# A change to a kernel

A Trainium2 kernel in raw Bass. Each change is traced through the code before it is run; then its result is given, and at the end why.

## The inputs

From the reference program:

~~~python
D_MODEL = 1024
BATCH = 1
SEQ = 1024
DEPTH = 1
HEAD_DIM = 64
N_HEADS = 8
N_KV_HEADS = 2
GQA_GROUP = N_HEADS // N_KV_HEADS
ATTN_WIDTH = N_HEADS * HEAD_DIM
KV_WIDTH = N_KV_HEADS * HEAD_DIM
POOL_WIDTH = D_MODEL // 2
POOL_WINDOWS = (2, 4, 8, 16)
N_POOL_GROUPS = len(POOL_WINDOWS)
POOL_GROUP_DIM = POOL_WIDTH // N_POOL_GROUPS
MAX_POOL_WINDOW = max(POOL_WINDOWS)
IN_WIDTH = ATTN_WIDTH + 2 * KV_WIDTH + POOL_WIDTH
MIX_WIDTH = ATTN_WIDTH + POOL_WIDTH
WINDOW = 128
BLOCK = 128
ROT_DIM = HEAD_DIM // 4
ROPE_THETA = 500000.0
D_FF = 4 * D_MODEL
N_MOD = 6
EPS = 1e-6
MAX_START = 1024
kernel_name = "hybrid_swa_sink_pool_adaln_block"
_drawn_inputs = setup_inputs
def setup_inputs(seed: int = 0) -> dict:
    key = jax.random.key(seed)
    ks = jax.random.split(key, 20)
    f32 = jnp.float32
    nrm = lambda k, shape, s: jax.random.normal(k, shape, f32) * s
    x = nrm(ks[0], (BATCH, SEQ, D_MODEL), 1.0)
    c = nrm(ks[1], (BATCH, D_MODEL), 1.0)
    start = jax.random.randint(ks[2], (BATCH, 1), 0, MAX_START, dtype=jnp.int32)
    positions = (start + jnp.arange(SEQ, dtype=jnp.int32)[None, :]).astype(jnp.int32)
    return {
        "x": x,
        "c": c,
        "positions": positions,
        "w_ada": nrm(ks[3], (DEPTH, D_MODEL, N_MOD * D_MODEL), 0.5 * D_MODEL ** -0.5),
        "b_ada": nrm(ks[4], (DEPTH, N_MOD * D_MODEL), 0.01),
        "norm1_g": 1.0 + nrm(ks[5], (DEPTH, D_MODEL), 0.05),
        "w_in": nrm(ks[6], (DEPTH, D_MODEL, IN_WIDTH), D_MODEL ** -0.5),
        "q_norm_g": 1.0 + nrm(ks[7], (DEPTH, HEAD_DIM), 0.05),
        "k_norm_g": 1.0 + nrm(ks[8], (DEPTH, HEAD_DIM), 0.05),
        "attn_sinks": nrm(ks[9], (DEPTH, N_HEADS), 0.5),
        "pool_w": nrm(ks[10], (DEPTH, N_POOL_GROUPS, POOL_GROUP_DIM, POOL_GROUP_DIM), POOL_GROUP_DIM ** -0.5),
        "pool_scale": 1.0 + nrm(ks[11], (DEPTH, POOL_WIDTH), 0.1),
        "w_o": nrm(ks[12], (DEPTH, MIX_WIDTH, D_MODEL), MIX_WIDTH ** -0.5),
        "norm2_g": 1.0 + nrm(ks[13], (DEPTH, D_MODEL), 0.05),
        "w_mlp_in": nrm(ks[14], (DEPTH, D_MODEL, D_FF), D_MODEL ** -0.5),
        "w_mlp_out": nrm(ks[15], (DEPTH, D_FF, D_MODEL), D_FF ** -0.5),
    }
def setup_inputs(seed=0):
    import zlib
    import numpy as np
    out = dict(_drawn_inputs(seed))
    spreads = {}
    factors = {'b_ada': 3.505,
     'norm1_g': 5.162,
     'q_norm_g': 8.0,
     'k_norm_g': 8.0,
     'attn_sinks': 200.0,
     'pool_scale': 2.726,
     'norm2_g': 7.256}
    for name, (base, spread) in spreads.items():
        noise = np.random.default_rng([zlib.crc32(name.encode()), seed]).standard_normal(out[name].shape)
        drawn = base * np.exp(spread * noise) if base else spread * noise
        out[name] = __import__('jax').numpy.asarray(drawn.astype(out[name].dtype))
    for name, factor in factors.items():
        out[name] = (out[name] * factor).astype(out[name].dtype)
    return out
~~~

## The kernel

This version passes the check below. Parts that the changes do not touch are left out, as marked.

~~~python
from contextlib import ExitStack
import concourse.bass as bass
import numpy as np
from concourse import mybir
P = 128
F32 = mybir.dt.float32
F32R = mybir.dt.float32r
BF16 = mybir.dt.bfloat16
I32 = mybir.dt.int32
ALU = mybir.AluOpType
ACT = mybir.ActivationFunctionType
AX_X = mybir.AxisListType.X
HEAD_DIM = 64
# ... lines 14 to 28 left out
def bcast(ap, axis, n):
    a = ap.unsqueeze(axis)
    shape = list(a.shape)
    shape[axis] = n
    return a.to_broadcast(shape)
def build(nc, x, c, positions, w_ada, b_ada, norm1_g, w_in, q_norm_g, k_norm_g, attn_sinks,
          pool_w, pool_scale, w_o, norm2_g, w_mlp_in, w_mlp_out, out):
    S, D = x.shape[1], x.shape[2]
    IN = w_in.shape[2]
    FF = w_mlp_in.shape[2]
    NH = attn_sinks.shape[1]
    PW = pool_scale.shape[1]
    AW = NH * HEAD_DIM
    KVW = (IN - AW - PW) // 2
    NKV = KVW // HEAD_DIM
    G = NH // NKV
    NP = pool_w.shape[1]
    NT = S // P
    KD = D // P
    NBLK = FF // FB
    NK = KD // 2
    HS = S // 2
    BAND = P + MAX_WINDOW
    NHD = NH + 2 * NKV
    QKV = AW + 2 * KVW
    SCALE = HEAD_DIM ** -0.5
# ... lines 55 to 62 left out
    with ExitStack() as ctx:
        def sem(name):
            return ctx.enter_context(nc.semaphore(name))
        def sb(name, shape, dt=F32):
            return ctx.enter_context(nc.sbuf_tensor(name, shape, dt))
        KB = 1024
        def over(name, shape, at, dt=F32):
            with ExitStack() as hold:
                if at:
                    hold.enter_context(nc.sbuf_tensor(name + "_below", [P, at // 4], F32))
                return hold.enter_context(nc.sbuf_tensor(name, shape, dt))
        ident = sb("ident", [P, P])
        ones = sb("ones", [P, P])
        small = sb("small", [P, 256])
        cols = sb("cols", [P, 72])
        a1, b1, a2, b2 = (small[:, 8 * j:8 * j + 8] for j in range(4))
        silu = small[:, 32:40]
        ctmp = small[:, 40:48]
        ssx = small[:, 48:56]
        rx = small[:, 56:64]
# ... lines 83 to 89 stand in the diff
        earg = small[:, 124:132]
        es = small[:, 132:140]
        den = small[:, 140:148]
# ... lines 93 to 98 stand in the diff
        acc = over("acc", [P, D], AT_ACC)
        with ExitStack() as mix_ctx:
            mix_ctx.enter_context(nc.sbuf_tensor("below_mix", [P, AT_R // 4], F32))
            def mb(name, shape, dt=F32):
                return mix_ctx.enter_context(nc.sbuf_tensor(name, shape, dt))
            wih = mb("w_in_hi", [P, KD, IN], F32R)
            wil = mb("w_in_lo", [P, KD, IN], F32R)
            xh = mb("xh", [P, 2, D])
            hTh = mb("hT_hi", [P, KD, P], F32R)
            hTl = mb("hT_lo", [P, KD, P], F32R)
            qkn = mb("qkn", [P, NHD, HEAD_DIM])
            squares = mb("squares", [P, D])
            qT = mb("qT", [P, NH, P], F32R)
            kT = mb("kT", [P, NKV, 2, 2, P], F32R)
            vv = mb("vv", [P, 4, NKV, 2, HEAD_DIM], F32R)
            pr = mb("probs", [P, NKV, G, 2 * P])
            pTh = mb("pT_hi", [P, NKV, 2, G, P], F32R)
# ... lines 116 to 122 left out
            gqk = mb("gqk", [P, 2, HEAD_DIM])
# ... lines 124 to 136 left out
        g2b = over("g2_rows", [P, D], AT_TOP)
# ... lines 138 to 153 left out
        yR = over("y_first", [P, 4, HS], AT_H + 32 * KB)
        yU = over("y_second", [P, 4, HS], AT_H + 40 * KB)
        xq = over("x2_quads", [P, 2, 4, HS], AT_H + 48 * KB)
        ytmp = over("y_temps", [P, 2, HS], AT_ACC)
# ... lines 158 to 160 left out
        psum = ctx.enter_context(nc.psum_tensor("psum", [P, 8, 512], F32))
        windows = psum[:, 1:3, 0:2 * BAND].rearrange("p b (g s) -> p b g s", s=BAND)
        def bank(j):
            return psum[:, j, :]
        def banks(j):
            return psum[:, j:j + 2, :].rearrange("p b n -> p (b n)")
# ... lines 167 to 177 left out
        place = {piece: n for n, piece in enumerate(stream)}
        assert EARLY % WIDE == RING and (len(stream) - EARLY) % RING == 0
# ... lines 180 to 186 stand in the diff
            if n < EARLY:
                return n % WIDE, n // WIDE + 1, n - WIDE
# ... lines 189 to 220 left out
        u_done, u_kept = sem("u_done"), sem("u_kept")
        band_done, pooled_kept, pout_done, pout_kept = sem("band_done"), sem("pooled_kept"), sem("pout_done"), sem("pout_kept")
# ... lines 223 to 229 stand in the diff
                                                       sem("den_ready"), sem("normed"))
        p_turned, pT_hi, pT_lo, pv_done, attn_kept = (sem("p_turned"), sem("pT_hi_ready"), sem("pT_lo_ready"),
# ... lines 232 to 251 left out
        step_done, tile_done = sem("step_done"), sem("tile_done")
        y_first, y_mixed = sem("y_first_kept"), sem("y_mixed")
        xq_in = [sem("xq_in0"), sem("xq_in1")]
        out_quad = [sem("out_quad0"), sem("out_quad1"), sem("out_quad2")]
        own = {e: sem(f"own_{e}") for e in ("act", "dve", "pool")}
# ... lines 257 to 262 stand in the diff
            return bank(7) if kv == 0 and i < NT - 2 else bank(0)
        def p_blocks(i, kv, blk=None):
# ... lines 265 to 270 stand in the diff
        HEAD_HI = ((0, "A11"), (0, "A12"), (0, "A21"), (0, "A22"), (1, "A11"), (1, "A21"), (1, "A12"), (1, "A22"))
        HEAD_SUMS = ((0, "C11"), (0, "C21"), (1, "C11"), (1, "C21"), "B12", (0, "C12"), (0, "C22"), (1, "C12"), (1, "C22"))
# ... lines 273 to 276 left out
        UP_NEXT = ("P1", "P5", "P6", "P2", "P7", "P4", "P3")
        MIX = ("U2", "U3", "C22", "C21", "C12", "S3", "S1", "S2", "S4")
        SQUARES = ("A22", "A12", "A21")
        W1_SUMS = ("S1", "S2", "S3", "S4")
        DOWN = ("P1", "P6", "P2", "P7", "P5", "P4", "P3")
        W2_LOADS = {"P1": ("B11",), "P6": ("B22", "B12", "B11"), "P2": ("B21",), "P7": (), "P5": ("B12", "B11"),
                    "P4": ("B11", "B21"), "P3": ("B22",)}
        STEPS = len(DOWN) * NBLK
        LAST = 4
        Y_STEPS = ([("U2", j) for j in range(4)] + [(n, j) for j in range(4) for n in ("Y11g", "Y11")]
                   + [("U3", j) for j in range(4)] + [(n, j) for j in range(4) for n in ("Y22s", "E", "Y22g", "Y22")]
# ... lines 288 to 332 left out
        def w2_summed_by(eng, n):
            if step_name(n) in ("P6", "P5", "P4", "P3"):
                eng.wait_ge(w2_summed, sum(step_name(m) in ("P6", "P5", "P4", "P3") for m in range(n + 1)))
# ... lines 336 to 341 left out
        class Chain:
            def __init__(self, eng, s, base=0):
                self.eng, self.s, self.n, self.base = eng, s, 0, base
            def step(self, ins):
                ins.then_inc(self.s, 1)
                self.n += 1
            def wait(self):
                self.eng.wait_ge(self.s, self.base + self.n)
# ... lines 350 to 405 left out
        def _(sp):
# ... lines 407 to 424 left out
            sp.dma_start(gqk[:, 0, :], q_norm_g.to_broadcast([P, HEAD_DIM])).then_inc(params_in, 16)
            sp.dma_start(gqk[:, 1, :], k_norm_g.to_broadcast([P, HEAD_DIM])).then_inc(params_in, 16)
            sp.dma_start(sink, attn_sinks.to_broadcast([P, NH])).then_inc(params_in, 16)
# ... lines 428 to 435 left out
            for n in range(place[("wo", 0)], len(stream)):
                kind, k = stream[n]
                if (kind, k) == ("wo", 4):
                    sp.wait_ge(kv_done, NT)
                    sp.dma_start(g1b[:, :], b_ada[:, G1 * D:G1 * D + D].to_broadcast([P, D])).then_inc(g1_in, 16)
# ... lines 441 to 454 left out
            def load_g2(k):
# ... lines 456 to 459 left out
                if k == KD:
                    sp.dma_start(g2in[:, :], b_ada[:, G2 * D:G2 * D + D].to_broadcast([P, D])).then_inc(g2_in, 16)
# ... lines 462 to 480 left out
            def load_step(n):
# ... lines 482 to 484 left out
                else:
                    sp.wait_ge(w1_lo if n < 2 else up_done, (7 * kept_count(NBLK - 2), 7 * kept_count(NBLK - 1), up_count(NBLK - 1, "P5"),
# ... lines 487 to 490 left out
                for j, quad in enumerate(W2_LOADS[name]):
                    i, h = int(quad[1]) - 1, int(quad[2]) - 1
                    sp.dma_start(raw2[s][:, 1 + j, :], w2[f, i, :, HS * h:HS * h + HS]).then_inc(raw2_in[s], 16)
            def load_x2(part, first, h):
                for j in range(4):
                    sp.dma_start(xq[:, part, j, :], x2_scr[first + j, :, HS * h:HS * h + HS]).then_inc(xq_in[part], 16)
            def store_out(part, first, h, name):
                for j in range(4):
                    sp.wait_ge(y_mixed, Y_COUNT[name, j])
                    sp.dma_start(out_rows[(first + j) * P:(first + j + 1) * P, HS * h:HS * h + HS],
                                 xq[:, part, j, :]).then_inc(out_quad[part], 16)
# ... lines 502 to 551 left out
            for j in range(4):
                sp.wait_ge(y_mixed, Y_COUNT["Y12", j])
                sp.dma_start(out_rows[j * P:(j + 1) * P, HS:D], yU[:, j, :]).then_inc(out_quad[2], 16)
# ... lines 555 to 558 left out
        def _(act):
            act.wait_ge(c_in, 16)
            nc.scalar.activation(ctmp, cin, ACT.Exp, scale=-1.0).then_inc(exp_c, 1)
# ... lines 562 to 565 left out
            def square_x(t):
# ... lines 567 to 569 left out
                nc.scalar.activation(junk, xh[:, t % 2, :], ACT.Square,
                                     accum_out=ssx[:, t:t + 1]).then_inc(x_squared, 1)
            def scale_x(t):
                act.wait_ge(x_root, t + 1)
                nc.scalar.activation(xh[:, t % 2, :], xh[:, t % 2, :], ACT.Copy,
                                     scale=rx[:, t:t + 1]).then_inc(x_scaled, 1)
# ... lines 576 to 616 left out
            def hi_pT(i, kv):
# ... lines 618 to 620 left out
                for blk in range(1 if i == 0 else 2):
                    nc.scalar.copy(pTh[:, kv, blk, :, :].rearrange("p h q -> p (h q)"), bank(4 + blk)).then_inc(pT_hi, 1)
# ... lines 623 to 630 left out
            def exps(i, kv):
                act.wait_ge(max_ready, 2 * i + kv + 1)
                w = P if i == 0 else 2 * P
# ... lines 634 to 640 stand in the diff
                if i >= 1:
                    act.wait_ge(scored, 2 * i)
                for e in range(2):
                    r = slice(64 * e, 64 * e + 64)
                    nc.scalar.copy(qT[r, :, :].rearrange("p (m e) q -> p m e q", e=2)[:, :, e, :],
                                   bank(1)[r, :].rearrange("p (m q) -> p m q", q=P))
                nc.scalar.copy(kT[:, :, 0, i % 2, :],
                               psum[:, 2, 0:NKV * P].rearrange("p (g n) -> p g n", g=NKV)).then_inc(qk_hi, 1)
            def keep_pout(i):
                act.wait_ge(pout_done, i + 1)
                nc.scalar.copy(slots[:, i, D - PW:D], bank(7)).then_inc(pout_kept, 1)
# ... lines 652 to 663 left out
            def keep_u(t):
# ... lines 665 to 667 left out
                nc.scalar.copy(usb[:, t % 2, :], bank(0)).then_inc(u_kept, 1)
            def square_q(t):
                act.wait_ge(q_done, t + 1)
                if t >= 1:
                    act.wait_ge(qk_sums, t)
                nc.scalar.activation(squares[:, 0:AW], bank(6), ACT.Square).then_inc(q_squared, 1)
            def square_kv(t):
# ... lines 675 to 677 left out
                nc.scalar.activation(squares[:, AW:AW + KVW], psum[:, 3, 0:KVW], ACT.Square).then_inc(kv_squared, 1)
            def hi_v(t):
                if t >= 4:
                    act.wait_ge(pv_done, 2 * (t - 2))
                nc.scalar.copy(vv[:, t % 4, :, 0, :],
                               psum[:, 3, KVW:2 * KVW].rearrange("p (g d) -> p g d", g=NKV)).then_inc(v_hi, 1)
# ... lines 684 to 743 left out
            def square_x2(i):
# ... lines 745 to 747 left out
                nc.scalar.activation(junk2, slots[:, i, :], ACT.Square,
                                     accum_out=ss2[:, i:i + 1]).then_inc(x2_squared, 1)
            def scale_x2(i):
                act.wait_ge(x2_root, i + 1)
                nc.scalar.activation(hx[:, :], slots[:, i, :], ACT.Copy, scale=r2[:, i:i + 1]).then_inc(x2_scaled, 1)
# ... lines 753 to 755 left out
            def make_h2_half(i):
                act.wait_ge(x2_turned, 2 * i + 2)
                for j in range(4):
                    k = NK + j
                    ins = nc.scalar.activation(h2F[:, i, 1, k, :], x2T_bank(i, 1)[:, j * P:(j + 1) * P], ACT.Identity,
                                               bias=b2[:, k:k + 1], scale=a2[:, k:k + 1])
# ... lines 762 to 776 left out
            def keep_head(b, c_):
# ... lines 778 to 784 left out
                nc.scalar.activation(act_quad(quad), bank(HEAD_BANK[b, c_]), ACT.Relu).then_inc(head_relu, 1)
# ... lines 786 to 844 left out
            def keep_first(b):
# ... lines 846 to 848 left out
                else:
                    act.wait_ge(up_mixed, mix_count(b - 1, "U3"))
                nc.scalar.copy(upt[:, 0, :], bank(4 * (b % 2))).then_inc(first_kept, 1)
            def keep_c11(b):
                act.wait_ge(up_done, up_count(b, "P2"))
                if b > HEAD:
                    act.wait_ge(c11_kept, kept_count(b - 1))
                nc.scalar.activation(upt[:, 1, :], bank(4 * (b % 2)), ACT.Relu).then_inc(c11_relu, 1)
# ... lines 857 to 870 left out
            def hi_step(n):
                raw2_landed(act, n)
                w2_summed_by(act, n)
                if n >= OPS2:
                    act.wait_ge(tile_done, 4 * (n - OPS2 + 1))
                else:
                    act.wait_ge(up_done, up_count(*((NBLK - 2, "P2"), (NBLK - 1, "P6"), (NBLK - 1, "P5"), (NBLK - 1, "P6"),
# ... lines 878 to 944 left out
            for n in range(5, STEPS):
                hi_step(n)
                if n == NBLK + 4:
                    for j in range(4):
                        act.wait_ge(tile_done, 4 * (NBLK - 1) + j + 1)
                        nc.scalar.copy(yR[:, j, :], bank(j)).then_inc(y_first, 1)
        @block.vector
        def _(dve):
# ... lines 953 to 957 left out
            own_d.wait()
            own_d.step(v.reciprocal(ctmp, ctmp))
            own_d.wait()
            own_d.step(v.tensor_tensor(silu, cin, ctmp, ALU.mult))
            own_d.wait()
            def add_piece(target_acc, piece, k, done):
                a = landed(dve, piece)
                if k == 0:
                    v.tensor_scalar(target_acc, a, silu[:, 0:1], None, ALU.mult).then_inc(done, 1)
                else:
                    v.scalar_tensor_tensor(out=target_acc, in0=a, scalar=silu[:, k:k + 1], in1=target_acc,
                                           op0=ALU.mult, op1=ALU.add).then_inc(done, 1)
            def angles():
# ... lines 971 to 977 left out
                own_d.wait()
                own_d.step(v.tensor_scalar(a1_, a0, float(1 / (2 * np.pi)), ROUND_MAGIC, ALU.mult, ALU.add))
                own_d.wait()
                own_d.step(v.tensor_scalar(a2_, a1_, -ROUND_MAGIC, None, ALU.add))
                own_d.wait()
                for part in (TWO_PI_1, TWO_PI_2, TWO_PI_3):
                    own_d.step(v.scalar_tensor_tensor(out=a0, in0=a2_, scalar=-part, in1=a0, op0=ALU.mult, op1=ALU.add))
                    own_d.wait()
                own_d.step(v.tensor_scalar(a0, a0, PI_LIMIT, -PI_LIMIT, ALU.min, ALU.max))
                own_d.wait()
                own_d.step(v.tensor_scalar(a3, a0, -1.0, None, ALU.mult))
                own_d.wait()
                own_d.step(v.tensor_tensor(a3, a3, a0, ALU.max))
                own_d.wait()
                v.tensor_scalar(a1_, a3, -1.0, float(np.pi / 2), ALU.mult, ALU.add).then_inc(angles_ready, 1)
            for n in range(2 * KD):
# ... lines 994 to 999 left out
                else:
                    a = landed(dve, ("sc1", KD - 1))
                    for h in range(2):
                        cut = slice(512 * h, 512 * h + 512)
                        v.scalar_tensor_tensor(out=acc_sc[:, cut], in0=a[:, cut], scalar=silu[:, KD - 1:KD],
                                               in1=acc_sc[:, cut], op0=ALU.mult, op1=ALU.add).then_inc(mod_summed, 1)
# ... lines 1006 to 1008 left out
                if n == KD + 2:
                    dve.wait_ge(rows_turned, 1)
                    v.tensor_copy(cols[:, :], psum[:, 4, 0:72]).then_inc(cols_ready, 1)
# ... lines 1012 to 1017 left out
            def scale_1(h):
# ... lines 1019 to 1021 left out
                own_d.wait()
                own_d.step(v.tensor_tensor(a1[:, c4], a1[:, c4],
                                           cols[:, 8 * SC1 + 4 * h:8 * SC1 + 4 * h + 4], ALU.add))
                own_d.wait()
                v.scalar_tensor_tensor(out=a1[:, c4], in0=a1[:, c4], scalar=1.0, in1=cols[:, 48 + 4 * h:52 + 4 * h],
                                       op0=ALU.add, op1=ALU.mult).then_inc(a1_ready, 1)
# ... lines 1028 to 1081 left out
            def maxes(i, kv):
# ... lines 1083 to 1088 left out
                elif kv == 0:
                    dve.wait_ge(mask_ready, 1)
                for h in range(G):
                    ins = v.tensor_tensor_reduce(out=pr[:, kv, h, 0:w], in0=banks(4)[:, 256 * h:256 * h + w],
                                                 in1=mask[:, m0:m0 + w], scale=1.0, scalar=-3e38, op0=ALU.add, op1=ALU.max,
# ... lines 1094 to 1101 stand in the diff
                g = slice(kv * G, kv * G + G)
                dve.wait_ge(exped, 2 * i + kv + 1)
                own_d.step(v.tensor_tensor(den[:, g], den[:, g], es[:, g], ALU.add))
                own_d.wait()
                if i >= 1:
                    dve.wait_ge(normed, 2 * (i - 1) + kv + 1)
                v.reciprocal(rden[:, g], den[:, g]).then_inc(den_ready, 1)
            def lo_qk(i):
                dve.wait_ge(qk_hi, i + 1)
                for e in range(2):
# ... lines 1112 to 1114 left out
                    v.tensor_tensor(lo, bank(1)[r, :].rearrange("p (m q) -> p m q", q=P), hi.bitcast(F32), ALU.subtract)
                v.tensor_tensor(kT[:, :, 1, i % 2, :], psum[:, 2, 0:NKV * P].rearrange("p (g n) -> p g n", g=NKV),
# ... lines 1117 to 1143 left out
            late_pieces = (range(0, 2), [], range(5, 8), range(8, 11), range(13, 15), range(16, 19), range(21, 23), [])
            def sum_qk(t):
                dve.wait_ge(q_squared, t + 1)
# ... lines 1147 to 1164 stand in the diff
                                vv[:, t % 4, :, 0, :].bitcast(F32), ALU.subtract).then_inc(v_lo, 1)
            dve.wait_ge(params_in, 16 * 5)
# ... lines 1167 to 1175 stand in the diff
            add_carry(0)
# ... lines 1177 to 1185 stand in the diff
                maxes(t - 2, 0)
                add_job_pieces(early_pieces[t])
                if t in (3, 5):
# ... lines 1189 to 1193 left out
                    own_d.wait()
                    if t == 5:
                        own_d.step(v.scalar_tensor_tensor(out=a2, in0=a2, scalar=1.0, in1=cols[:, 56:64],
                                                          op0=ALU.add, op1=ALU.mult))
                        own_d.wait()
# ... lines 1199 to 1205 left out
                else:
                    lo_qk(t - 1)
                    dens(t - 2, 1)
# ... lines 1209 to 1214 stand in the diff
                sum_qk(t)
                if t == NT - 1:
# ... lines 1217 to 1220 left out
                    lo_h(t + 1, 0)
                add_carry(t)
# ... lines 1223 to 1229 stand in the diff
                if t == 2:
                    add_job_pieces(late_pieces[2])
            def make_h2_half(i):
                dve.wait_ge(x2_turned, 2 * i + 1)
                for k in range(NK):
                    ins = v.tensor_scalar(h2F[:, i, 1, k, :], x2T_bank(i, 0)[:, k * P:(k + 1) * P],
                                          a2[:, k:k + 1], b2[:, k:k + 1], ALU.mult, ALU.add)
                ins.then_inc(h2_half[0], 1)
            def make_x2(i):
                dve.wait_ge(wo_used, 2 * i + 2)
                v.tensor_tensor(slots[:, i, :], banks(1 if i % 2 else 6), g1b[:, :], ALU.mult).then_inc(x2_gated, 1)
# ... lines 1241 to 1243 left out
            def add_g2(k):
# ... lines 1245 to 1249 left out
                if k == 0:
                    v.tensor_scalar(acc[:, :], g2in[:, :], silu[:, 0:1], None, ALU.mult).then_inc(job_summed, 1)
                else:
                    v.scalar_tensor_tensor(out=acc[:, :], in0=g2in[:, :], scalar=silu[:, k:k + 1], in1=acc[:, :],
                                           op0=ALU.mult, op1=ALU.add).then_inc(job_summed, 1)
# ... lines 1255 to 1297 left out
            def sum_pair(j):
# ... lines 1299 to 1307 left out
                own_d.wait()
# ... lines 1309 to 1313 left out
            def sum_fourth():
# ... lines 1315 to 1319 left out
                own_d.wait()
                v.tensor_tensor(t4, t4, f32(h2T[:, 0:NK, 1, NK:KD, :]), ALU.subtract).then_inc(t4_made, 1)
            def sum_third():
# ... lines 1323 to 1325 left out
                own_d.wait()
# ... lines 1327 to 1390 left out
            def mix_block(b):
                o = 4 * (b % 2)
                r1, u2, u3 = upt[:, 0, :], upt[:, 2, :], upt[:, 3, :]
                dve.wait_ge(up_done, up_count(b, "P6"))
# ... lines 1395 to 1397 left out
                v.tensor_tensor(u2, bank(o + 1), r1, ALU.add).then_inc(up_mixed, 1)
                if b == HEAD:
                    sum_head(1)
                dve.wait_ge(up_done, up_count(b, "P7"))
                v.tensor_tensor(u3, bank(o + 1), r1, ALU.add).then_inc(up_mixed, 1)
                stored(b, "A22")
                mixed(b, "U3")
                v.tensor_tensor(act_quad("A22"), bank(o + 2), u3, ALU.add).then_inc(up_mixed, 1)
                dve.wait_ge(up_done, up_count(b, "P4"))
                stored(b, "A12")
                v.tensor_tensor(act_quad("A12"), u3, bank(o + 3), ALU.subtract).then_inc(up_mixed, 1)
# ... lines 1409 to 1412 left out
                v.tensor_tensor(act_quad("S1"), bank(o + 2), u2, ALU.add).then_inc(up_mixed, 1)
# ... lines 1414 to 1428 left out
            def sum_step(n):
# ... lines 1430 to 1433 left out
                if name == "P3":
                    v.tensor_tensor(r[:, 1, :], r[:, 1, :], g2b[:, HS:D], ALU.mult).then_inc(w2_summed, 1)
                    return
                if name == "P6":
                    dve.wait_ge(up_done, 7 * kept_count(NBLK - 1))
                    own_d.step(v.tensor_tensor(chain[:, f, :], r[:, 1, :], r[:, 2, :], ALU.subtract))
                    own_d.wait()
                    v.tensor_tensor(r[:, 1, :], chain[:, f, :], r[:, 3, :], ALU.add).then_inc(w2_summed, 1)
                elif name == "P5":
                    v.tensor_tensor(r[:, 1, :], r[:, 1, :], r[:, 2, :], ALU.subtract).then_inc(w2_summed, 1)
                else:
                    own_d.step(v.tensor_tensor(r[:, 1, :], r[:, 1, :], chain[:, f, :], ALU.add))
                    own_d.wait()
                    v.tensor_tensor(r[:, 1, :], r[:, 1, :], r[:, 2, :], ALU.subtract).then_inc(w2_summed, 1)
            def lo_step(n):
                dve.wait_ge(op2_hi, n + 1)
                o, r = op2[n % OPS2], raw2[n % RAWS2]
                if step_name(n) == "P7":
                    v.tensor_tensor(o[:, 1, 0, :], r[:, 0, :], f32(o[:, 0, 0, :]), ALU.subtract)
                    v.tensor_tensor(o[:, 1, 1, :], chain[:, n % NBLK, :], f32(o[:, 0, 1, :]), ALU.subtract).then_inc(op2_lo_dve, 1)
                else:
# ... lines 1455 to 1491 stand in the diff
                if n + 2 < STEPS:
# ... lines 1493 to 1500 stand in the diff
                dve.wait_ge(xq_in[1], 128)
                y_done("Eg", j)
                v.tensor_tensor(yU[:, j, :], yU[:, j, :], xq[:, 1, j, :], ALU.add).then_inc(y_mixed, 1)
            for j in range(4):
                dve.wait_ge(tile_done, 4 * (STEPS - LAST) + LAST * (j + 1))
                y_done("Ex", j)
                v.tensor_tensor(yU[:, j, :], bank(j), yU[:, j, :], ALU.add).then_inc(y_mixed, 1)
        @block.gpsimd
        def _(pool):
            own_p = Chain(pool, own["pool"])
            g = nc.gpsimd
            own_p.step(g.memset(ident[:, :], 0.0))
            own_p.wait()
            g.affine_select(out=ident[:, :], in_=ident[:, :], compare_op=ALU.not_equal, fill=1.0, base=0,
                            pattern=[[-1, P]], channel_multiplier=1).then_inc(ident_made, 1)
            own_p.step(g.memset(mhalf, -0.5))
            pool.wait_ge(ident_made, 2)
            own_p.step(g.memset(mask[:, 0:2 * P], 0.0))
            own_p.wait()
# ... lines 1520 to 1523 left out
            own_p.wait()
            g.tensor_copy(mask[:, 2 * P:3 * P], mask[:, 0:P]).then_inc(mask_ready, 1)
            def band_of(i, cut, base):
# ... lines 1527 to 1529 left out
                own_p.wait()
                own_p.step(g.affine_select(out=cut, in_=cut, compare_op=ALU.is_ge, fill=0.0, base=w - 1 - base,
                                           pattern=[[-1, n]], channel_multiplier=1))
                own_p.wait()
# ... lines 1534 to 1538 left out
            own_p.wait()
            for i, w in enumerate(POOL_WINDOWS):
                for s in range(w - 1):
                    own_p.step(g.memset(band[:, i, s:s + 1], float(np.float32(1.0) / np.float32(s + 1))))
                own_p.wait()
                band_of(i, band[:, i, 0:P], 0)
                own_p.step(less_token(i, P))
                own_p.wait()
                own_p.step(g.memset(band[:, i, P:BAND], 1.0 / w))
                own_p.wait()
                band_of(i, band[:, i, P:BAND], P)
            own_p.step(g.tensor_copy(small[:, 200:201], small[:, 164:165]))
            pool.wait_ge(own["pool"], own_p.n)
            g.tensor_copy(small[:, 201:202], small[:, 164:165]).then_inc(consts_made, 1)
            def normalise(i, kv):
# ... lines 1554 to 1556 left out
                g.tensor_tensor(pr[:, kv, :, 0:w], pr[:, kv, :, 0:w], bcast(rden[:, r], 2, w), ALU.mult).then_inc(normed, 1)
            def root(dst, src, n, done):
                own_p.step(g.tensor_scalar(dst, src, 1.0 / n, EPS, ALU.mult, ALU.add))
                own_p.wait()
                g.tensor_tensor(dst, dst, mhalf[:, 0:dst.shape[1]], ALU.pow).then_inc(done, 1)
            def root_x(t):
                pool.wait_ge(x_squared, t + 1)
                root(rx[:, t:t + 1], ssx[:, t:t + 1], D, x_root)
# ... lines 1565 to 1570 left out
            for t in range(NT):
# ... lines 1572 to 1575 left out
                elif 3 <= t and t + 1 < NT:
                    root_x(t + 1)
                if t >= 2:
                    normalise(t - 2, 1)
# ... lines 1580 to 1595 stand in the diff
                for j in range(2):
                    own_p.step(g.tensor_tensor(rot[:, j, :, :, :], part, bcast(trig[:, t, 2 * j:2 * j + 2, :], 1, NHD),
                                               ALU.mult))
                own_p.wait()
                own_p.step(g.tensor_tensor(part[:, :, 0, :], rot[:, 0, :, 0, :], rot[:, 0, :, 1, :], ALU.subtract))
                g.tensor_tensor(part[:, :, 1, :], rot[:, 1, :, 0, :], rot[:, 1, :, 1, :], ALU.add).then_inc(qk_roped, 1)
                if t == 0:
                    pool.wait_ge(band_done, 1)
                    for i, w in enumerate(POOL_WINDOWS):
                        own_p.step(g.memset(band[:, i, 0:w], 1.0 / w))
                        own_p.wait()
                        band_of(i, band[:, i, 0:w], 0)
                        if i + 1 < NP:
                            own_p.step(less_token(i, w))
                            own_p.wait()
# ... lines 1611 to 1685 left out
        def _(pe):
# ... lines 1687 to 1754 left out
            def project_u(t):
# ... lines 1756 to 1759 left out
                project(bank(0), QKV, IN, t, u=True).then_inc(u_done, 1)
# ... lines 1761 to 1774 left out
            def turn_qk(i):
                pe.wait_ge(qk_roped, i + 1)
# ... lines 1777 to 1800 left out
            tr(psum[:, 4, 0:72], rows[0:72, :], 72).then_inc(rows_turned, 1)
# ... lines 1802 to 1809 left out
            for h in range(2):
                pe.wait_ge(mod_summed, 2 * KD + h)
                turn_sums(bank(2 + h), acc_sc[:, 512 * h:512 * h + 512]).then_inc(sc1_turned, 1)
# ... lines 1813 to 1815 left out
            project(bank(6), 0, AW, 0).then_inc(q_done, 1)
            project(psum[:, 3, 0:2 * KVW], AW, QKV, 0).then_inc(kv_done, 1)
# ... lines 1818 to 1824 stand in the diff
            project(psum[:, 3, 0:2 * KVW], AW, QKV, 1).then_inc(kv_done, 1)
            turn_qk(0)
# ... lines 1827 to 1830 left out
            for t in range(2, NT):
# ... lines 1832 to 1840 left out
                if t == 2:
                    pe.wait_ge(carry_kept, 2)
# ... lines 1843 to 1849 stand in the diff
                        pe.wait_ge(h_half[h], 4)
                    turn_qk(1)
                elif t + 1 < NT:
# ... lines 1853 to 1856 left out
                project(psum[:, 3, 0:2 * KVW], AW, QKV, t).then_inc(kv_done, 1)
# ... lines 1858 to 1866 left out
            def project_out(i, k):
                pair = 1 if i % 2 else 6
                if k == 0:
                    if i >= 2:
                        pe.wait_ge(x2_gated, i - 1)
# ... lines 1872 to 1878 stand in the diff
                if k % 4 == 0:
                    pe.wait_ge(mix_lo, 2 * i + k // 4 + 1)
                for n in range(2):
                    ins = three(bank(pair + n), mTh[:, k, :], mTl[:, k, :], woh[:, k, 512 * n:512 * n + 512],
# ... lines 1883 to 1888 left out
            def turn_x2(i, h):
# ... lines 1890 to 1893 left out
                elif h == 1:
# ... lines 1895 to 1959 left out
            def up_product(b, name):
# ... lines 1961 to 1973 left out
                else:
                    pe.wait_ge(up_mixed, mix_count(b - 2, {"P6": "U3", "P5": "C12", "P4": "C21"}[name]))
                if b == HEAD and name in ("P5", "P6", "P7", "P4"):
                    pe.wait_ge(t_lo, {"P5": 1, "P4": 2, "P6": 3, "P7": 4}[name])
# ... lines 1978 to 2023 left out
            for b in range(HEAD, NBLK):
                for name in UP_NEXT:
                    up_product(b, name)
                    n = b - HEAD - KD - 1
                    if n in (0, 1) and name == "P6":
# ... lines 2029 to 2031 left out
                        mm(bank(at), ones[:, :], acc[:, HS * n:HS * n + HS], start=True, stop=True).then_inc(mod_turned, 1)
            def down_tile(n, j):
                name, p, f = step_name(n), n // NBLK, n % NBLK
                first = 4 * (p % 2)
# ... lines 2036 to 2038 left out
                if f == 0:
# ... lines 2040 to 2045 left out
                    elif name == "P2":
                        pe.wait_ge(y_first, j + 1)
                    else:
                        pe.wait_ge(y_mixed, Y_COUNT[{"P7": "U2", "P5": "Y11g", "P4": "U3", "P3": "E"}[name], j])
                cut = slice(j * P, (j + 1) * P)
                three(bank(first + j), o[:, 0, 0, cut], o[:, 1, 0, cut], o[:, 0, 1, :], o[:, 1, 1, :],
                      fresh and f == 0, f == NBLK - 1, not fresh).then_inc(tile_done, 1)
# ... lines 2053 to 2074 left out
~~~

## The check

Each version is built for the chip and then run in the instruction-level simulator with its race detector on. The run must end, and the outputs must be finite and agree with the reference within bounds. A version can fail by a data race, a semaphore race, a deadlock, NaN or inf, wrong values, a read of memory that it has not written, or a refusal by the build. The simulator fills memory that was never written with NaN and refuses most reads of bytes that still belong to an earlier tile.

## Change 1, to the kernel above

~~~diff
--- before.py
+++ after.py
@@ -83,7 +83,7 @@
         ss2 = small[:, 64:72]
         r2 = small[:, 72:80]
         ssq = small[:, 80:90]
-        rq = small[:, 90:100]
+        rqs = small[:, 204:234]
         sink = small[:, 100:108]
         nsink = small[:, 108:116]
         negm = small[:, 116:124]
@@ -93,6 +93,7 @@
         rden = small[:, 148:156]
         mx = small[:, 156:164]
         mhalf = small[:, 164:174]
+        mr = small[:, 90:98]
         AT_SLOTS, AT_RAW, AT_ACC, AT_R, AT_H, AT_TOP = 0, 32 * KB, 48 * KB, 52 * KB, 132 * KB, 196 * KB
         slots = over("slots", [P, NT, D], AT_SLOTS)
         raw = over("raw", [P, RING, 1024], AT_RAW)
@@ -180,7 +181,7 @@
         EARLY_USE = EARLY // WIDE + 1
         MLP_USE = EARLY_USE + (len(stream) - 4 - EARLY) // RING
         WO_POOL, WO_DVE = (0, 5, 6), (1, 2, 3, 4, 7)
-        JOB_LOADS = (6, 0, 6, 3, 4, 4, 1, 0)
+        JOB_LOADS = (4, 2, 6, 3, 4, 4, 1, 0)
         adaln_jobs = ("sh2", "sc2", "g1", "g2")
         mod_of = {"sh1": SH1, "sc1": SC1, "g1": G1, "sh2": SH2, "sc2": SC2, "g2": G2}
         def buffer_of(n):
@@ -223,7 +224,7 @@
         carry_added, carry_kept = sem("carry_added"), sem("carry_kept")
         q_done, kv_done = sem("q_done"), sem("kv_done")
         q_squared, kv_squared, qk_sums, qk_root = sem("q_squared"), sem("kv_squared"), sem("qk_sums"), sem("qk_root")
-        q_normed, k_normed, qk_roped = sem("q_normed"), sem("k_normed"), sem("qk_roped")
+        q_gained, k_normed, qk_roped = sem("q_gained"), sem("k_normed"), sem("qk_roped")
         qk_turned, qk_hi, qk_lo = sem("qk_turned"), sem("qk_hi"), sem("qk_lo")
         v_hi, v_lo = sem("v_hi"), sem("v_lo")
         scored, max_ready, exped, den_ready, normed = (sem("scored"), sem("max_ready"), sem("exped"),
@@ -257,6 +258,8 @@
         block = ctx.enter_context(nc.Block())
         def hT(t):
             return (hT1[:, 0, :, :], hT1[:, 1, :, :]) if t == 1 else (hTh, hTl)
+        def rq(t):
+            return rqs[:, NHD_ROOTS * (t % 3):NHD_ROOTS * (t % 3) + NHD_ROOTS]
         def xT_banks(t):
             return banks({0: 6, 1: 4, 2: 4}.get(t, 1))
         def attn_bank(i, kv):
@@ -265,6 +268,7 @@
             if blk is None:
                 blk = 0 if i == 0 else 1
             return (kv if i == 0 else 2 * (2 * i + kv) - 2) + blk + 1
+        NHD_ROOTS = NH + NKV
         QUADS = ("A11", "A22", "A12", "S1", "S3", "S2", "S4")
         QUAD_OF = {"P1": "A11", "P2": "A12", "P3": "S4", "P4": "A22", "P5": "S1", "P6": "S2", "P7": "S3"}
         HEAD = 2
@@ -634,7 +638,7 @@
                 for h in range(G):
                     hh = kv * G + h
                     nc.scalar.activation(pr[:, kv, h, 0:w], pr[:, kv, h, 0:w], ACT.Exp,
-                                         bias=negm[:, hh:hh + 1], scale=SCALE, accum_out=den[:, hh:hh + 1])
+                                         bias=negm[:, hh:hh + 1], scale=rq(i)[:, hh:hh + 1], accum_out=den[:, hh:hh + 1])
                 nc.scalar.activation(es[:, kv * G:kv * G + G], earg[:, kv * G:kv * G + G], ACT.Exp).then_inc(exped, 1)
             def hi_qk(i):
                 act.wait_ge(qk_turned, i + 1)
@@ -1094,8 +1098,10 @@
                                                  accum_out=mx[:, kv * G + h:kv * G + h + 1])
                 own_d.step(ins)
                 own_d.wait()
-                own_d.step(v.scalar_tensor_tensor(out=negm[:, g], in0=mx[:, g], scalar=-SCALE, in1=nsink[:, g],
-                                                  op0=ALU.mult, op1=ALU.min))
+                own_d.step(v.scalar_tensor_tensor(out=mr[:, g], in0=mx[:, g], scalar=-1.0, in1=rq(i)[:, g],
+                                                  op0=ALU.mult, op1=ALU.mult))
+                own_d.wait()
+                own_d.step(v.tensor_tensor(negm[:, g], mr[:, g], nsink[:, g], ALU.min))
                 own_d.wait()
                 v.tensor_tensor(earg[:, g], sink[:, g], negm[:, g], ALU.add).then_inc(max_ready, 1)
             def dens(i, kv):
@@ -1147,18 +1153,20 @@
                 dve.wait_ge(kv_squared, t + 1)
                 v.tensor_reduce(ssq, squares[:, 0:AW + KVW]
                                 .rearrange("p (h d) -> p h d", d=HEAD_DIM), AX_X, ALU.add).then_inc(qk_sums, 1)
-            def norm_q(t):
-                dve.wait_ge(qk_root, t + 1)
+            def gain_q(t):
+                dve.wait_ge(q_squared, t + 1)
                 if t >= 1:
                     dve.wait_ge(qk_turned, t)
                 v.tensor_tensor(qkn[:, 0:NH, :], bank(6).rearrange("p (h d) -> p h d", d=HEAD_DIM),
-                                bcast(rq[:, 0:NH], 2, HEAD_DIM), ALU.mult).then_inc(q_normed, 1)
+                                bcast(gqk[:, 0, :], 1, NH), ALU.mult).then_inc(q_gained, 1)
             def norm_k(t):
                 dve.wait_ge(v_hi, t + 1)
+                dve.wait_ge(qk_root, t + 1)
                 for e in range(NKV):
-                    ins = v.tensor_scalar(qkn[:, NH + 2 * e:NH + 2 * e + 2, :],
-                                          bcast(psum[:, 3, HEAD_DIM * e:HEAD_DIM * (e + 1)], 1, 2),
-                                          rq[:, NH + e:NH + e + 1], None, ALU.mult)
+                    ins = v.scalar_tensor_tensor(out=qkn[:, NH + 2 * e:NH + 2 * e + 2, :],
+                                                 in0=bcast(psum[:, 3, HEAD_DIM * e:HEAD_DIM * (e + 1)], 1, 2),
+                                                 scalar=rq(t)[:, NH + e:NH + e + 1], in1=bcast(gqk[:, 1, :], 1, 2),
+                                                 op0=ALU.mult, op1=ALU.mult)
                 ins.then_inc(k_normed, 1)
                 v.tensor_tensor(vv[:, t % 4, :, 1, :],
                                 psum[:, 3, KVW:2 * KVW].rearrange("p (g d) -> p g d", g=NKV),
@@ -1167,9 +1175,11 @@
             own_d.step(v.tensor_scalar(nsink, sink, -1.0, None, ALU.mult))
             v.tensor_tensor(poolw[:, :, :].rearrange("p g d -> p (g d)"),
                             poolw[:, :, :].rearrange("p g d -> p (g d)"), scale_row, ALU.mult).then_inc(poolw_ready, 1)
+            own_d.step(v.tensor_scalar(gqk[:, 0, :], gqk[:, 0, :], SCALE, None, ALU.mult))
+            own_d.wait()
+            gain_q(0)
             sum_qk(0)
             angles()
-            norm_q(0)
             norm_k(0)
             make_h(2, 0)
             make_h(2, 1)
@@ -1177,9 +1187,9 @@
             lo_h(2, 0)
             lo_h(2, 1)
             add_job_pieces(late_pieces[0])
+            gain_q(1)
             sum_qk(1)
             lo_qk(0)
-            norm_q(1)
             norm_k(1)
             add_carry(1)
             for t in range(2, NT):
@@ -1209,6 +1219,7 @@
                     add_job_pieces(late_pieces[t])
                 if 3 <= t and t + 1 < NT:
                     make_h(t + 1, 0)
+                gain_q(t)
                 lo_pT(t - 2, 0)
                 if 3 <= t and t + 1 < NT:
                     make_h(t + 1, 1)
@@ -1223,7 +1234,6 @@
                 if t + 1 < NT:
                     lo_h(t + 1, 1)
                 add_attn(t - 2, 1)
-                norm_q(t)
                 if t == NT - 1:
                     lo_wo(1)
                 norm_k(t)
@@ -1455,37 +1465,36 @@
                     v.tensor_tensor(o[:, 1, :, :], r[:, 0:2, :], f32(o[:, 0, :, :]), ALU.subtract).then_inc(op2_lo_dve, 1)
             def y_done(name, j):
                 dve.wait_ge(y_mixed, Y_COUNT[name, j])
-            def gather(n):
+            def gather(n, j):
                 name, first = DOWN[n], 4 * (n % 2)
-                for j in range(4):
-                    dve.wait_ge(tile_done, 4 * (NBLK * (n + 1) - 1) + j + 1)
-                    o, t = bank(first + j), ytmp[:, j % 2, :]
-                    if name == "P6":
-                        dve.wait_ge(y_first, j + 1)
-                        v.tensor_tensor(yU[:, j, :], o, yR[:, j, :], ALU.add).then_inc(y_mixed, 1)
-                    elif name == "P2":
-                        v.tensor_tensor(t, o, g2b[:, 0:HS], ALU.mult).then_inc(y_mixed, 1)
-                        dve.wait_ge(xq_in[0], 64)
-                        y_done("Y11g", j)
-                        v.tensor_tensor(xq[:, 0, j, :], t, xq[:, 0, j, :], ALU.add).then_inc(y_mixed, 1)
-                    elif name == "P7":
-                        v.tensor_tensor(yR[:, j, :], o, yR[:, j, :], ALU.add).then_inc(y_mixed, 1)
-                    elif name == "P5":
-                        y_done("U3", j)
-                        v.tensor_tensor(t, o, yR[:, j, :], ALU.add).then_inc(y_mixed, 1)
-                        v.tensor_tensor(yU[:, j, :], o, yU[:, j, :], ALU.add).then_inc(y_mixed, 1)
-                        y_done("Y22s", j)
-                        v.tensor_tensor(t, t, g2b[:, HS:D], ALU.mult).then_inc(y_mixed, 1)
-                        dve.wait_ge(xq_in[1], 64)
-                        y_done("Y22g", j)
-                        v.tensor_tensor(xq[:, 1, j, :], t, xq[:, 1, j, :], ALU.add).then_inc(y_mixed, 1)
-                    elif name == "P4":
-                        v.tensor_tensor(t, yR[:, j, :], o, ALU.subtract).then_inc(y_mixed, 1)
-                        y_done("Y21s", j)
-                        v.tensor_tensor(t, t, g2b[:, 0:HS], ALU.mult).then_inc(y_mixed, 1)
-                        dve.wait_ge(xq_in[0], 128)
-                        y_done("Y21g", j)
-                        v.tensor_tensor(xq[:, 0, j, :], t, xq[:, 0, j, :], ALU.add).then_inc(y_mixed, 1)
+                dve.wait_ge(tile_done, 4 * (NBLK * (n + 1) - 1) + j + 1)
+                o, t = bank(first + j), ytmp[:, j % 2, :]
+                if name == "P6":
+                    dve.wait_ge(y_first, j + 1)
+                    v.tensor_tensor(yU[:, j, :], o, yR[:, j, :], ALU.add).then_inc(y_mixed, 1)
+                elif name == "P2":
+                    v.tensor_tensor(t, o, g2b[:, 0:HS], ALU.mult).then_inc(y_mixed, 1)
+                    dve.wait_ge(xq_in[0], 64)
+                    y_done("Y11g", j)
+                    v.tensor_tensor(xq[:, 0, j, :], t, xq[:, 0, j, :], ALU.add).then_inc(y_mixed, 1)
+                elif name == "P7":
+                    v.tensor_tensor(yR[:, j, :], o, yR[:, j, :], ALU.add).then_inc(y_mixed, 1)
+                elif name == "P5":
+                    y_done("U3", j)
+                    v.tensor_tensor(t, o, yR[:, j, :], ALU.add).then_inc(y_mixed, 1)
+                    v.tensor_tensor(yU[:, j, :], o, yU[:, j, :], ALU.add).then_inc(y_mixed, 1)
+                    y_done("Y22s", j)
+                    v.tensor_tensor(t, t, g2b[:, HS:D], ALU.mult).then_inc(y_mixed, 1)
+                    dve.wait_ge(xq_in[1], 64)
+                    y_done("Y22g", j)
+                    v.tensor_tensor(xq[:, 1, j, :], t, xq[:, 1, j, :], ALU.add).then_inc(y_mixed, 1)
+                elif name == "P4":
+                    v.tensor_tensor(t, yR[:, j, :], o, ALU.subtract).then_inc(y_mixed, 1)
+                    y_done("Y21s", j)
+                    v.tensor_tensor(t, t, g2b[:, 0:HS], ALU.mult).then_inc(y_mixed, 1)
+                    dve.wait_ge(xq_in[0], 128)
+                    y_done("Y21g", j)
+                    v.tensor_tensor(xq[:, 0, j, :], t, xq[:, 0, j, :], ALU.add).then_inc(y_mixed, 1)
             for b in range(HEAD, NBLK):
                 mix_block(b)
             for n in range(STEPS):
@@ -1493,8 +1502,8 @@
                     sum_step(n + 2)
                 if n > 1 and n not in POOL_STEPS:
                     lo_step(n)
-                if n % NBLK == 4 and n > NBLK + 4:
-                    gather(n // NBLK - 1)
+                if n >= 2 * NBLK and n % NBLK in (4, 6, 8, 10):
+                    gather(n // NBLK - 1, n % NBLK // 2 - 2)
             for j in range(4):
                 y_done("E", j)
                 v.tensor_tensor(yU[:, j, :], yU[:, j, :], g2b[:, HS:D], ALU.mult).then_inc(y_mixed, 1)
@@ -1580,16 +1589,13 @@
                 pool.wait_ge(qk_sums, t + 1)
                 if t >= 1:
                     pool.wait_ge(k_normed, t)
-                root(rq, ssq, HEAD_DIM, qk_root)
+                root(rq(t), ssq, HEAD_DIM, qk_root)
                 if t == 0:
                     root_x(2)
                     pool.wait_ge(params_in, 16 * 5)
                 if t == NT - 1:
                     lo_wo(0)
                 pool.wait_ge(k_normed, t + 1)
-                own_p.step(g.tensor_tensor(qkn[:, 0:NH, :], qkn[:, 0:NH, :], bcast(gqk[:, 0, :], 1, NH), ALU.mult))
-                own_p.step(g.tensor_tensor(qkn[:, NH:NHD, :], qkn[:, NH:NHD, :], bcast(gqk[:, 1, :], 1, 2 * NKV), ALU.mult))
-                own_p.wait()
                 if t == 0:
                     pool.wait_ge(trig_ready, 4)
                 part = qkn[:, :, 0:ROT_DIM].rearrange("p h (a f) -> p h a f", a=2)
@@ -1818,7 +1824,7 @@
             project_u(1)
             pool_windows(0)
             turn_x(2)
-            pe.wait_ge(q_normed, 1)
+            pe.wait_ge(q_gained, 1)
             project(bank(6), 0, AW, 1).then_inc(q_done, 1)
             pool_out(0)
             pe.wait_ge(v_lo, 1)
@@ -1843,7 +1849,7 @@
                     turn_x(3)
                 else:
                     turn_qk(t - 1)
-                pe.wait_ge(q_normed, t)
+                pe.wait_ge(q_gained, t)
                 project(bank(6), 0, AW, t).then_inc(q_done, 1)
                 if t == 2:
                     for h in range(2):
@@ -1872,7 +1878,7 @@
                     elif i == 1:
                         pe.wait_ge(mod_taken, 4)
                     else:
-                        pe.wait_ge(q_normed, NT)
+                        pe.wait_ge(q_gained, NT)
                         pe.wait_ge(pout_kept, NT)
                 if i == 0:
                     wo_lo_made(pe, k)
~~~

### Trace

1. The hunks, in order.
- `rq` (small 90:100) becomes `rqs` (204:234).
- `mr` takes 90:98.
- `JOB_LOADS` changes from 6,0 to 4,2.
- Semaphore `q_normed` becomes `q_gained`.
- `rq(t)` is a slot of ten columns, t % 3, with `NHD_ROOTS`.
- `exps` takes `rq(i)` as its scale.
- `maxes` forms `mr`, then `negm`.
- `norm_q` becomes `gain_q`; `norm_k` gains a root wait and the gain row.
- `gqk[:, 0, :]` is multiplied by SCALE, and the `gain_q` calls move earlier.
- `gather` takes one j per call, and its calls spread over steps 4, 6, 8, 10.
- Pool writes `rq(t)` and loses two gain multiplies and a wait.
- Three PE waits are renamed.

2. Columns. NH = 8 and NKV = 2, so `NHD_ROOTS` is 10 and the slots are 204:214, 214:224 and 224:234, inside 256. The printed neighbours are 200:202 (constants) and `mhalf` 164:174. `mr` needs 8 of the freed 10 columns. `NHD_ROOTS` is assigned after `def rq` but before any call. `root` uses `mhalf[:, 0:10]`, which is 10 wide.

3. Arithmetic. The raw score is q·g·SCALE against normalised k. The per-query root belongs on the partition axis of `pr`, where `scale=rq(i)[:, hh:hh + 1]` reads it. The root is positive, so the row maximum scales with it: `mr = -mx * rq`, `negm = min(mr, nsink)`. Rotation is linear, so it commutes with the row root, and the gain still precedes rotation. `gqk[:, 0, :]` is scaled once. `norm_k` uses row 1, unscaled. The additive mask is now multiplied by the root instead of 0.125. Its fill is in left-out lines, but raw q has a spread of order five, so the root is near 0.2 and the mask is no weaker.

4. Does every reader of `rq(t)` follow its writer? `norm_k(t)` waits `qk_root >= t + 1`. `maxes(t, ...)` runs later on the same engine. `exps(t, ...)` waits `max_ready`, which follows on from there. The new `mr` step has `own_d.wait()` before and after it, so `negm` does not read a stale statistic; the Trainium skill's Vector page names such a semaphore among the cures.

5. Is a root slot overwritten too soon? Slot 0 is written at t = 0, 3, 6. At t = 3 Pool first calls `normalise(1, 1)`; its wait line is left out, but `den_ready` is the semaphore `dens` raises for it after `exped >= 4`. ACT runs tile 0's exps before those of tile 1, so tile 0's readers are finished. At t = 7, slot 1 follows `normalise(5, 1)`, past tile 4. Two slots' worth of lag inside three slots closes this.

6. `ssq` has one copy. `sum_qk(t + 1)` rewrites it while Pool's `root(rq(t), ssq, ...)` reads it. `norm_q` used to carry the wait; now `norm_k(t)` has `dve.wait_ge(qk_root, t + 1)`, ahead of `sum_qk(t + 1)` for t = 0, 1 and in the loop. Closed.

7. Operands of the new instructions. `gain_q` reads `bank(6)` and one SBUF input, shape [P, 8, 64]. `norm_k` has one PSUM input [P, 2, 64], one SBUF input of equal shape and a pointer scalar, so there is a single PSUM tensor, as the skill's PSUM page asks. All start at partition 0. `gqk` has landed by `params_in` 80, the count Pool used for the same rows, and the scaled row is followed by `own_d.wait()` before `gain_q(0)`.

8. Bank 6. `gain_q(t)` waits `q_squared >= t + 1`, so PE has written and ACT has finished reading. PE waits `q_gained >= t` before `project(bank(6), 0, AW, t)`. At the end `project_out` waits `q_gained` NT = 8, and eight `gain_q` calls occur: 0, 1 and 2..7. No ACT/DVE overlap on that bank.

9. `qkn`. `gain_q(t)` waits `qk_turned >= t`, so tile t-1 is transposed before overwriting; `norm_k(t)` follows. Pool waits `k_normed >= t + 1`, and `gain_q(t)` precedes that on the Vector queue. For `rot`, Pool's removed wait covered the earlier subtract; the wait inside `root` covers it still, and the add is covered by `qk_roped` → `turn_qk` → `gain_q` → `k_normed`.

10. Can the earlier `gain_q` deadlock? For t = 1 it needs `turn_qk(0)`, which needs rope 0 (`k_normed` 1, trig) and on PE `v_lo` 1; all precede it. `square_q(1)` needs `qk_sums` 1, also earlier. For t = 5, DVE order is `lo_qk(4)`, `dens(3, 1)`, `make_h(6, 0)`, `gain_q(5)`, `lo_pT(3, 0)`. `lo_qk(4)` already needs `turn_qk(4)` on PE, directly before the q projection 5, so PE cannot be waiting for `lo_pT(3, 0)` there. What remains is whether ACT places `square_q(5)` behind something needing `lo_pT(3, 0)`; ACT's order is left out. For t = 2, `turn_qk(1)` waits `h_half` 4; the DVE branch for t = 2 is left out, though `lo_qk(1)` has the same need.

11. `JOB_LOADS`: the sum stays 24. DVE consumes pieces 0, 1 at t = 0 and none late at t = 1; six are loaded by the end of t = 1 either way. Pieces 4 and 5 need ring slots of 0 and 1, released before `gain_q(1)`. Closed as far as printed.

12. `gather`. Old calls were at n = 2·NBLK + 4 and so on, for products 1..5. New ones cover the same products with j = (n % NBLK)/2 - 2 = 0, 1, 2, 3. All four need NBLK > 10. FB is left out; a step contracts one 128-row slice per half (`w2[f, i, :, ...]` into P partitions), so FB is 256 and NBLK 16. The increment order in `y_mixed` is unchanged, so `Y_COUNT` holds. PE's first reuse, product 3 waiting for U2, is at n = 48, after j = 3 at n = 42. Product 4 waits for Y11g, done at 58 < 64.

13. Could SP wait for j = 3 before issuing loads that DVE needs to get to step 10? `store_out` waits `Y_COUNT[name, 3]`; before that gather DVE now needs `sum_step` at offset 12, formerly 6. SP's placement among `load_step` calls is left out. This is a real exposure, not a shown cycle.

14. Forecast. The printed lines close each new access. The riskiest is the three-slot root reuse, closed by `normalise(t - 2, 1)` ahead of `root(rq(t), ...)`. The remaining doubt is a hang through SP's or ACT's left-out order. A pass is expected.

Verdict before the run: it passes the check (chance of passing: 75 in 100).

### Result

The version passed the check.

## Why change 1 passed

A near version failed with a data race:

~~~text
PsumBankConflict: PSUM bank conflict (core 0): DVE READ(psum) and the earlier Activation READ(psum) both use PSUM bank 6, partitions 0-31, and nothing orders them: the earlier instruction is Activation instruction #36 and engine DVE is only synchronized with Activation instructions through #33.
Prior Instruction I-1127 : ACT Activation wait:S[q_done]>=1 out=[dt.float32@squares_set:[[1024, 128], [1, 512]]] in=[dt.float32@psum_set+3072:[[4096, 128], [1, 512]], 0, 1, 0] func=ActivationFunctionType.Square  update:S[q_squared]++1
[cut]
~~~

From that version to this one:

~~~diff
--- before.py
+++ after.py
@@ -1155,5 +1155,5 @@
                                 .rearrange("p (h d) -> p h d", d=HEAD_DIM), AX_X, ALU.add).then_inc(qk_sums, 1)
             def gain_q(t):
-                dve.wait_ge(q_done, t + 1)
+                dve.wait_ge(q_squared, t + 1)
                 if t >= 1:
                     dve.wait_ge(qk_turned, t)
@@ -1826,5 +1826,4 @@
             turn_x(2)
             pe.wait_ge(q_gained, 1)
-            pe.wait_ge(q_squared, 1)
             project(bank(6), 0, AW, 1).then_inc(q_done, 1)
             pool_out(0)
@@ -1852,5 +1851,4 @@
                     turn_qk(t - 1)
                 pe.wait_ge(q_gained, t)
-                pe.wait_ge(q_squared, t)
                 project(bank(6), 0, AW, t).then_inc(q_done, 1)
                 if t == 2:
@@ -1882,5 +1880,4 @@
                     else:
                         pe.wait_ge(q_gained, NT)
-                        pe.wait_ge(q_squared, NT)
                         pe.wait_ge(pout_kept, NT)
                 if i == 0:
~~~

The likeliest place to break was PSUM bank 6. `square_q(t)` on ACT reads it, and so does the new `gain_q(t)` on DVE, which now comes before `sum_qk(t)` in the warm-up tiles and much earlier than that point's `norm_q(t)` in the loop.

The removed `norm_q(t)` waited for `qk_root`. Pool raises that only after `qk_sums`, which DVE raises after `q_squared`. That chain kept the two reads of bank 6 apart. `gain_q(t)` no longer has it, so its own `dve.wait_ge(q_squared, t + 1)` must do the work.

The near version had `dve.wait_ge(q_done, t + 1)` there. That orders DVE behind PE's projection only. ACT's read starts on the same semaphore: the message shows I-1127, a Square with `wait:S[q_done]>=1` and `update:S[q_squared]++1`, reading bank 6, and a DVE read that nothing orders after it. The message does not print the DVE instruction; likely it is `gain_q(0)`.

The deciding rule is in the message and in the Trainium skill's PSUM page: two different engines must not access one bank and 32-partition quadrant at the same time, reads against reads included. The page reports this pairing raising `PSUM_COLLISION` on trn2; this near version on a chip is not run.

With `q_squared` awaited, `q_gained` also implies that ACT has finished, so PE's waits on `q_gained` cover both readers.

The trace in hindsight. The forecast was right. Step 8 decided it: `gain_q(t)` waits for `q_squared >= t + 1`, so ACT's read of bank 6 is finished before DVE's begins. Steps 5 and 6 close the three root slots and the single `ssq`; their counts recompute correctly.

Step 10 left ACT's order and the DVE branch for t = 2 open, and step 13 left SP's placement open; the pass settles both as no hang in the simulator. Step 11 rested on left-out lines for how `JOB_LOADS` is used. Step 12 inferred FB as 256 and NBLK as 16 from a left-out constant.

To carry over. When a Vector read of a PSUM bank is moved ahead of the semaphore chain that used to follow a ScalarE read of that bank, check that its new wait is on ScalarE's completion and not only on the matmul's, since two reads also conflict.
